# A change to a kernel

A Trainium2 kernel in raw Bass. Each change is traced through the code before it is run; then its result is given, and at the end why.

## The inputs

From the reference program:

~~~python
D_MODEL = 1024
BATCH = 1
SEQ = 512
DEPTH = 1
EPS = 1e-6
ATTN_GROUPS = ((128, 1), (512, 4), (2048, 16))
N_GROUPS = 3
HEADS_PER_GROUP = 8
HEAD_DIM = 64
ATTN_WIDTH = HEADS_PER_GROUP * HEAD_DIM
N_ATTN_HEADS = N_GROUPS * HEADS_PER_GROUP
ATTN_QKV_COLS = N_GROUPS * 3 * ATTN_WIDTH
NUM_BUCKETS = 32
REL_MAX_DISTANCE = 1024
NEG_INF = -1e30
HG_HEADS = 8
HG_DK = D_MODEL // HG_HEADS
HG_DV = D_MODEL // HG_HEADS
HG_WIDTH = HG_HEADS * HG_DV
HG_CHUNK = 32
SPLIT_SIZES = (ATTN_QKV_COLS, ATTN_WIDTH, HG_WIDTH, HG_WIDTH, HG_WIDTH, HG_WIDTH, HG_WIDTH, D_MODEL, D_MODEL)
IN_COLS = ATTN_QKV_COLS + ATTN_WIDTH + 5 * HG_WIDTH + 2 * D_MODEL
DEPTH_2 = 2
GRID_W = 64
CTX_LEN = 256
ROPE_BASE = 10000.0
Q_BLOCK = 128
MLA_HEADS = D_MODEL // 128
MLA_NOPE = 64
MLA_ROPE = 32
MLA_QK = MLA_NOPE + MLA_ROPE
MLA_V = 64
Q_LORA = 3 * D_MODEL // 8
KV_LORA = D_MODEL // 4
MLA_IN = Q_LORA + KV_LORA + MLA_ROPE
CONV_CH = D_MODEL // 2
CONV_K = 31
EVEN_IN = MLA_IN + 2 * CONV_CH
def setup_inputs(seed=0):
    out = dict(first_inputs(seed))
    for name, value in second_inputs(seed + 1).items():
        if name != "x":
            out[name + "_2"] = value
    return out
def setup_inputs(seed=0):
    import zlib
    import numpy as np
    out = dict(_drawn_inputs(seed))
    spreads = {}
    factors = {'norm_w': 3.387,
     'q_norm_w': 8.0,
     'k_norm_w': 8.0,
     'rel_bias': 3.243,
     'lb_fwd': 2.718,
     'lb_bwd': 2.696,
     'hg_norm_w': 6.39,
     'ada_b_2': 3.071,
     'norm1_g_2': 4.514,
     'norm2_g_2': 3.748,
     'mla_q_norm_2': 8.0,
     'mla_w_uq_2': 3.321,
     'mla_kv_norm_2': 8.0,
     'mla_q_g_2': 8.0,
     'mla_k_g_2': 8.0,
     'cv_dw_b_2': 8.0,
     'cv_ln_g_2': 6.342,
     'cv_ln_b_2': 27.902,
     'rw_w2_2': 7.208,
     'rw_a2_2': 3.444,
     'rw_k_k_2': 200.0,
     'rw_k_a_2': 30.043,
     'rw_r_k_2': 3.926,
     'rw_gn_g_2': 64.0,
     'rw_gn_b_2': 200.0,
     'na_q_g_2': 21.482,
     'na_k_g_2': 22.069,
     'na_rpb_2': 25.338,
     'rw_a0_2': 3.941}
    for name, (base, spread) in spreads.items():
        noise = np.random.default_rng([zlib.crc32(name.encode()), seed]).standard_normal(out[name].shape)
        drawn = base * np.exp(spread * noise) if base else spread * noise
        out[name] = jnp.asarray(drawn.astype(out[name].dtype))
    for name, factor in factors.items():
        out[name] = (out[name] * factor).astype(out[name].dtype)
    return out
~~~

## The kernel

This version passes the check below. Parts that the changes do not touch are left out, as marked.

~~~python
from contextlib import ExitStack, contextmanager
import math
import numpy as np
import concourse.bass as bass
from concourse import mybir
F32 = mybir.dt.float32
I32 = mybir.dt.int32
U32 = mybir.dt.uint32
ALU = mybir.AluOpType
ACT = mybir.ActivationFunctionType
AX = mybir.AxisListType
P = 128
D = 1024
KT = D // P
SEQ = 512
CTX = 256
NT = SEQ // P
NC = CTX // P
NX = NT + NC
ALLTOK = SEQ + CTX
# ... lines 21 to 23 left out
BANK = 512
GROUPS = ((128, 1), (512, 4), (2048, 16))
NG = len(GROUPS)
AH = 8
# ... lines 28 to 42 left out
MH, NOPE, ROPE, MV = 8, 64, 32, 64
# ... lines 44 to 46 left out
CONV_CH, CONV_K = D // 2, 31
GRID_W = 64
RH, RN = 8, 64
RD = RH * RN
LORA = 64
RW_IN = 3 * RD + 4 * LORA + 128
NA_H, NA_D, WIN_H, WIN_W = 8, 64, 8, 16
NE = 16
CAP_X = 2 * SEQ // NE
CAP_C = 2 * CTX // NE
class Signal:
    def __init__(self, nc, name):
        self.sem = nc.alloc_semaphore(name)
        self.n = 0
    def one(self):
        self.n += 1
        return 1
    def sixteen(self):
        self.n += 16
        return 16
class Core:
# ... lines 68 to 70 left out
        self.step = Signal(nc, f"step_done_{side}")
        self.landed = Signal(nc, f"data_landed_{side}")
        self.stored = Signal(nc, f"data_stored_{side}")
        self.filled = Signal(nc, f"bank_filled_{side}")
# ... lines 75 to 81 left out
        self.ring = None
        self.bank = banks
        self.emptied_by = []
        self.names = 0
    def settle(self, eng):
        eng.wait_ge(self.step.sem, self.step.n)
        eng.wait_ge(self.landed.sem, self.landed.n)
        eng.wait_ge(self.stored.sem, self.stored.n)
        eng.wait_ge(self.filled.sem, self.filled.n)
        eng.wait_ge(self.emptied_v.sem, self.emptied_v.n)
        eng.wait_ge(self.emptied_s.sem, self.emptied_s.n)
    def load(self, dst, src):
        q = self.nc.sync
        q.wait_ge(self.step.sem, self.step.n)
        q.wait_ge(self.stored.sem, self.stored.n)
        q.wait_ge(self.filled.sem, self.filled.n)
        q.wait_ge(self.emptied_v.sem, self.emptied_v.n)
        q.wait_ge(self.emptied_s.sem, self.emptied_s.n)
        q.dma_start(dst, src, allow_slow_non_contiguous=True).then_inc(self.landed.sem, self.landed.sixteen())
    def store(self, dst, src):
        q = self.nc.sync
        q.wait_ge(self.step.sem, self.step.n)
        q.wait_ge(self.landed.sem, self.landed.n)
        q.wait_ge(self.emptied_v.sem, self.emptied_v.n)
        q.wait_ge(self.emptied_s.sem, self.emptied_s.n)
        q.dma_start(dst, src, allow_slow_non_contiguous=True).then_inc(self.stored.sem, self.stored.sixteen())
    @contextmanager
    def scope(self):
        with ExitStack() as es:
            def sb(name, shape, dt=F32, side=None):
                self.names += 1
                return es.enter_context(self.nc.sbuf_tensor(f"{name}_{self.side[0]}{self.names}", list(shape), dt,
                                                            side=side or self.side))
            yield sb
    def begin(self, banks):
        self.settle(self.nc.tensor)
        self.bank = banks
# ... lines 119 to 122 left out
        for eng in (nc.sync, nc.vector, nc.scalar):
# ... lines 124 to 127 left out
        for eng in (nc.sync, nc.tensor, nc.vector, nc.scalar):
# ... lines 129 to 146 left out
    return bass.AP(ap.tensor, ap.offset, [list(x) for x in ap.ap] + [[0, n]])
# ... lines 148 to 150 left out
def dram(ap, offset, pattern):
    return bass.AP(ap.tensor, ap.offset + offset, [list(x) for x in pattern])
# ... lines 153 to 156 left out
def products(core, n, fill, take, who=None, chunks=0, load=None, last_of=None, first_of=None, ready=False, early=()):
    who = who or (lambda i: "v")
    nc = core.nc
    sp, pe, dve, act = nc.sync, nc.tensor, nc.vector, nc.scalar
# ... lines 161 to 171 left out
    for c, (slot, sem, count) in enumerate(early):
        arrived[first_of(c)] = (sem, count)
        core.slot_free[slot] = f0 + last_of(c) + 1
    for c in range(len(early), chunks):
        slot = core.chunk % 2
        if core.slot_free[slot]:
            sp.wait_ge(core.filled.sem, core.slot_free[slot])
        for ins in load(sp, c, core.ring[slot]):
            ins.then_inc(core.weights[slot].sem, core.weights[slot].sixteen())
        arrived[first_of(c)] = (core.weights[slot].sem, core.weights[slot].n)
        core.slot_free[slot] = f0 + last_of(c) + 1
# ... lines 183 to 189 left out
    for i in range(n):
# ... lines 191 to 194 left out
        fill(pe, i, core.bank[(g0 + i) % nb]).then_inc(core.filled.sem, core.filled.one())
    for i in range(n):
        if who(i) == "v":
            dve.wait_ge(core.filled.sem, f0 + i + 1)
            take(dve, i, core.bank[(g0 + i) % nb]).then_inc(core.emptied_v.sem, core.emptied_v.one())
    for i in range(n):
        if who(i) == "s":
            act.wait_ge(core.filled.sem, f0 + i + 1)
            take(act, i, core.bank[(g0 + i) % nb]).then_inc(core.emptied_s.sem, core.emptied_s.one())
def copy(core, eng, dst, src):
    if eng is core.nc.scalar:
        return eng.activation(dst, src, ACT.Copy)
    return eng.tensor_copy(dst, src)
def turns(i):
    return "v" if i % 2 == 0 else "s"
def weight_load(slot, src, kt, c0, n):
    cols = src.shape[-1]
    return lambda sp: sp.dma_start(slot, dram(src, c0, [[cols, P], [P * cols, kt], [1, n]]))
def rows_of_tile(x):
    return math.prod(x.shape[1:])
def prefetch(core, kt, w, c0, ncols):
    sp, width = core.nc.sync, core.ring[0].shape[2]
    early = []
    for c in range(min(2, -(-ncols // width))):
        slot, n = core.chunk % 2, min(width, ncols - c * width)
        if core.slot_free[slot]:
            sp.wait_ge(core.filled.sem, core.slot_free[slot])
        landed = core.weights[slot]
        weight_load(core.ring[slot][:, :kt, :n], w, kt, c0 + c * width, n)(sp).then_inc(landed.sem, landed.sixteen())
        early.append((slot, landed.sem, landed.n))
        core.chunk += 1
    return early
def dense(core, xT, kt, tokens, w, c0, ncols, take, transposed=False, who=None, width=512, ready=True, tiles=None,
# ... lines 228 to 246 left out
    at, ring = core.chunk - len(early), core.ring
# ... lines 248 to 263 left out
    def load(sp, c, slot):
        n = min(width, ncols - c * width)
        return [weight_load(slot[:, :kt, :n], w, kt, c0 + c * width, n)(sp)]
    products(core, len(groups), fill, taken, who or turns, chunks, load,
             lambda c: last[c], lambda c: first[c], ready, early)
def transposes(core, jobs, ident, scale=None):
# ... lines 270 to 286 left out
def rstd_of(core, ss, n, eps):
    dve, act = core.nc.vector, core.nc.scalar
    step, landed, stored = core.step, core.landed, core.stored
# ... lines 290 to 295 left out
def rms_tokens(core, sb, x, out, nt, n, eps=EPS):
    dve, act = core.nc.vector, core.nc.scalar
    step, landed, stored = core.step, core.landed, core.stored
# ... lines 299 to 307 left out
def rms_heads(core, x, heads, n, gain, scale=1.0):
    dve, act = core.nc.vector, core.nc.scalar
    step, landed, stored = core.step, core.landed, core.stored
# ... lines 311 to 326 left out
def softmax_rows(core, s, rows, n, neg_max, den):
    dve, act = core.nc.vector, core.nc.scalar
    step, landed, stored = core.step, core.landed, core.stored
# ... lines 330 to 348 left out
BIAS_AT = ((0, 384, 1), (384, 256, STRIDE), (640, 256, STRIDE))
# ... lines 350 to 416 left out
def first_norm(core, I, C, X, x_landed, h, hT):
    nc = core.nc
    dve, act = nc.vector, nc.scalar
    step = core.step
    with core.scope() as sb:
# ... lines 422 to 436 left out
        core.nc.tensor.wait_ge(core.landed.sem, core.landed.n)
# ... lines 438 to 447 left out
def first_attention(core, I, C, X, x_landed, hT, ya, scratch):
    nc = core.nc
    dve, act = nc.vector, nc.scalar
    step, landed, stored = core.step, core.landed, core.stored
    NQ = NT * AH
    PAIRS = AH // 2
    with core.scope() as lasting:
# ... lines 455 to 458 left out
        with core.scope() as sb:
            qkT = sb("qkT", [P, NG, 2, PAIRS, SEQ])
            v = sb("v", [P, NG * NT + 1, AW])
            bias = sb("bias", [P, AH, SEQ])
            gain = sb("gain", [P, NG, HD])
            def bias_rows():
                with core.scope() as sb2:
# ... lines 466 to 476 left out
                    def fill(pe, g, bank):
                        at, n, _ = BIAS_AT[g]
                        return pe.matmul(bank[:AH, :n], table[:, g * AH:(g + 1) * AH], onehot[:, at:at + n],
                                         start=True, stop=True)
                    def take(eng, g, bank):
                        at, n, _ = BIAS_AT[g]
# ... lines 483 to 488 left out
            def bias_tiles():
                sp = nc.sync
                sp.wait_ge(stored.sem, stored.n)
                for g in range(NG):
                    at, n, _ = BIAS_AT[g]
                    cols = COLS[g]
                    c0 = at + n // 2 - (P // 2 if g == 0 else 0) - (P - 1)
                    sp.dma_start(bias[:, :, cols], dram(scratch, c0, [[1, P], [REL_N, AH],
                                                                      [1, cols.stop - cols.start]])) \
                        .then_inc(bias_landed.sem, bias_landed.sixteen())
            with core.weight_ring(512):
# ... lines 500 to 502 left out
                with core.scope() as sb2:
# ... lines 504 to 523 left out
                    def turn(u):
                        g, j = units[u]
                        if j:
                            transpose_tokens(core, x[u % 2], qkT[:, g, j], NT, C["ident"])
                            return
                        def fill(pe, i, bank):
                            for t in range(NT):
                                ins = pe.matmul(bank[:, t * P:t * P + P], x[u % 2][:, t, i * P:i * P + P],
                                                flip[:, :], start=True, stop=True)
                            return ins
                        products(core, PAIRS, fill, lambda e, i, bank: copy(core, e, qkT[:, g, j, i, :], bank[:, :]),
                                 turns)
# ... lines 536 to 556 left out
def attention_heads(core, flip, sb, qkT, v, bias, top, den, u):
# ... lines 558 to 570 left out
    def blocks(t):
        a, b, _ = keys(t)
# ... lines 573 to 587 left out
    def scores_dve(h):
        if h >= 2:
            dve.wait_ge(t_filled.sem, (h - 1) * NT)
        for t in range(NT):
            n = h * NT + t
            a, b, _ = keys(t)
# ... lines 594 to 603 left out
    def exp_act(h):
        act.wait_ge(max_ready.sem, h + 1)
        for t in range(NT):
            a, b, _ = keys(t)
# ... lines 608 to 624 left out
    def turned(eng, h, t):
# ... lines 626 to 635 left out
    def turned_dve(h):
        for t in (0, 2):
# ... lines 638 to 640 left out
            turned(dve, h, t).then_inc(t_taken_v.sem, t_taken_v.one())
    def turned_act(h):
        for t in (1, 3):
# ... lines 644 to 646 left out
            turned(act, h, t).then_inc(t_taken_s.sem, t_taken_s.one())
# ... lines 648 to 668 left out
    for eng in (pe, dve, act):
# ... lines 670 to 683 left out
    for eng in (pe, dve, act, nc.sync):
# ... lines 685 to 687 left out
def merge_groups(core, I, C, flip, sb, hT, top, den, u, ya):
    nc = core.nc
    dve, act = nc.vector, nc.scalar
    step = core.step
    PAIRS = AH // 2
    oT = sb("attendedT", [P, PAIRS, SEQ])
    gate = sb("gateT", [P, PAIRS, SEQ])
# ... lines 695 to 711 left out
    with core.weight_ring(512):
# ... lines 713 to 743 left out
        dve.tensor_tensor(oT[:, :, :], oT[:, :, :], gate[:, :, :], ALU.mult).then_inc(step.sem, step.one())
        dense(core, oT, AW // P, SEQ, I["w_proj_a"], 0, D,
              lambda e, tt, col, n, ps: copy(core, e, ya[:, tt, col:col + n], ps), ready=False)
def log_decays(core, I, hT, bounds, z, k, d):
    nc = core.nc
    dve, act = nc.vector, nc.scalar
    step = core.step
    W = core.ring[0].shape[2]
# ... lines 752 to 766 left out
    step = core.step
# ... lines 768 to 788 left out
def gated_recurrence(core, I, C, hT, oT, spare):
    nc = core.nc
    pe, dve, act = nc.tensor, nc.vector, nc.scalar
    step = core.step
    CH = GLA_CHUNK
    NCH = SEQ // CH
# ... lines 795 to 927 left out
def first_block(core, I, C, X, x_landed, scratch, spill, mod_dram):
    nc = core.nc
    dve, act = nc.vector, nc.scalar
    step, landed, stored = core.step, core.landed, core.stored
    with core.scope() as sb:
# ... lines 933 to 938 left out
        with core.scope() as sb2:
            oT = sb2("recurrentT", [P, HH, SEQ])
            with core.beside(6) as other:
                weave(gated_recurrence(core, I, C, hT, oT, X[:, NT:NX, :].rearrange("p t (a b) -> p (t a) b", b=HB * P)),
                      modulation(other, I, C, mod_dram))
            core.load(X[:, NT:NX, :], I["ctx_2"][0].rearrange("(t p) d -> p t d", p=P))
            with core.weight_ring(512):
                with core.scope() as sb3:
# ... lines 947 to 964 left out
                    dense(core, hT, KT, SEQ, I["w_in"], OFF_GB, D,
                          lambda e, ct, t0, n, ps: e.activation(gb[:, ct, t0:t0 + n], ps, ACT.Silu),
                          transposed=True, who=lambda i: "s")
                    core.settle(dve)
                    dve.tensor_tensor(oT[:, :, :], oT[:, :, :], gb[:, :, :], ALU.mult).then_inc(step.sem, step.one())
                with core.scope() as sb3:
                    ya = sb3("attention_out", [P, NT, D])
                    yb = sb3("recurrence_out", [P, NT, D])
                    core.load(ya[:, :, :], spill)
                    dense(core, oT, HH, SEQ, I["w_proj_b"], 0, D,
                          lambda e, tt, col, n, ps: copy(core, e, yb[:, tt, col:col + n], ps), ready=False)
                    g = sb3("gate", [P, NT, D])
                    for off, y in ((OFF_ZGA, ya), (OFF_ZGB, yb)):
                        dense(core, hT, KT, SEQ, I["w_in"], off, D,
                              lambda e, tt, col, n, ps: e.activation(g[:, tt, col:col + n], ps, ACT.Sigmoid),
                              who=lambda i: "s")
                        core.settle(dve)
                        dve.tensor_tensor(y[:, :, :], y[:, :, :], g[:, :, :], ALU.mult).then_inc(step.sem, step.one())
                    dve.wait_ge(step.sem, step.n)
                    dve.tensor_tensor(ya[:, :, :], ya[:, :, :], yb[:, :, :], ALU.add).then_inc(step.sem, step.one())
                    transpose_tokens(core, ya, oT, NT, C["ident"])
                dense(core, oT, KT, SEQ, I["w_out"], 0, D,
                      lambda e, tt, col, n, ps: e.tensor_tensor(X[:, tt, col:col + n], X[:, tt, col:col + n],
                                                                ps, ALU.add), who=lambda i: "v", ready=False)
SH1, SC1, G1, SH2, SC2, G2 = range(6)
MOD = 6 * D
def modulation(core, I, C, mod_dram):
# ... lines 992 to 1005 stand in the diff
        act.activation(rows[:, :], rows[:, :], ACT.Silu).then_inc(step.sem, step.one())
        transposes(core, [(cT[:, :], [rows[:, :]])], C["ident"])
# ... lines 1008 to 1042 stand in the diff
def modulation_columns(core, C, mod_dram, layer, cols):
    with core.scope() as sb:
        rows = sb("mod_rows", [2 * 6 * KT, P])
        core.load(rows[:, :], mod_dram[layer].rearrange("w (j p) -> (w j) p", p=P))
        transposes(core, [(cols, [rows[:, :]])], C["ident"])
def norm_scales(core, cols, norm_g, layer, sc, scale):
    dve = core.nc.vector
    step, landed, stored = core.step, core.landed, core.stored
    with core.scope() as sb:
        g = sb("norm_gain", [P, KT])
        load_columns(core, g[:, :], norm_g, layer * D, KT)
        core.settle(dve)
        dve.tensor_scalar(scale, cols[:, :, sc, :], 1.0, None, ALU.add).then_inc(step.sem, step.one())
        dve.wait_ge(step.sem, step.n)
        dve.tensor_tensor(scale, scale, mid(g[:, :], 2), ALU.mult).then_inc(step.sem, step.one())
def modulated(core, xn, hT, scale, cols, sh, ident, nx=NX):
    jobs = []
    for k in range(KT):
        jobs.append((k, 0, 0, NT))
        if nx > NT:
            jobs.append((k, 1, NT, NX))
    def fill(pe, i, bank):
        k, w, a, b = jobs[i]
        for t in range(a, b):
            ins = pe.transpose(bank[:, (t - a) * P:(t - a) * P + P], xn[:, t, k * P:k * P + P], ident[:, :])
# ... lines 1068 to 1073 left out
def gated_output(core, catT, w, X, mod_dram, layer, tokens):
    dve = core.nc.vector
    step, landed, stored = core.step, core.landed, core.stored
    nt = tokens // P
    with core.scope() as sb:
        y = sb("mixed", [P, nt, D])
        g = sb("gate_rows", [P, 2, D])
        for which in range(2):
            load_rows(core, g[:, which, :], mod_dram, (layer * 2 + which) * MOD + G1 * D, D)
# ... lines 1083 to 1088 left out
def route(core, I, C, X, layer, nx, cols, sel_dram, xs):
    nc = core.nc
    dve, act = nc.vector, nc.scalar
    step, landed, stored = core.step, core.landed, core.stored
    parts = [(0, 0, NT, CAP_X)] + ([(1, NT, NX, CAP_C)] if nx > NT else [])
    with core.scope() as sb:
        xn = sb("normed", [P, nx, D])
        scale = sb("scale", [P, 2, KT])
        rms_tokens(core, sb, X, xn, nx, D)
        norm_scales(core, cols, I["norm2_g_2"], layer, SC2, scale[:, :, :])
        logits = sb("affinity", [P, nx, NE])
        with core.scope() as sb2:
            hT = sb2("hT", [P, KT, nx * P])
            router = sb2("router", [P, KT, NE])
            core.load(router[:, :, :], I["moe_router_2"][layer].rearrange("(k p) e -> p k e", p=P))
            modulated(core, xn, hT, scale, cols, SH2, C["ident"], nx)
            def fill(pe, t, bank):
                for k in range(KT):
                    ins = pe.matmul(bank[:, :NE], hT[:, k, t * P:t * P + P], router[:, k, :],
# ... lines 1108 to 1114 left out
        dve.tensor_tensor(logits[:, :, :], logits[:, :, :], bc(top[:, :], NE), ALU.subtract).then_inc(step.sem, step.one())
# ... lines 1116 to 1122 left out
        dve.tensor_tensor(logits[:, :, :], logits[:, :, :], bc(top[:, :], NE), ALU.mult).then_inc(step.sem, step.one())
# ... lines 1124 to 1127 left out
        gates = sb("gates", [NE, CAP_X + CAP_C])
        index = sb("index", [NE, CAP_X + CAP_C], U32)
        number = sb("number", [NE, CAP_X + CAP_C])
        off = 0
        for w, a, b, cap in parts:
            part = aff[:, a * P:b * P]
            for r in range(off, off + cap, 8):
                core.settle(dve)
                dve.max(gates[:, r:r + 8], part).then_inc(step.sem, step.one())
                dve.wait_ge(step.sem, step.n)
                dve.max_index(index[:, r:r + 8], gates[:, r:r + 8], part).then_inc(step.sem, step.one())
                dve.wait_ge(step.sem, step.n)
                dve.match_replace(part, gates[:, r:r + 8], part, -1.0).then_inc(step.sem, step.one())
            dve.wait_ge(step.sem, step.n)
            dve.tensor_copy(number[:, off:off + cap], index[:, off:off + cap]).then_inc(step.sem, step.one())
# ... lines 1143 to 1145 left out
        with core.scope() as sb2:
# ... lines 1147 to 1149 left out
            for w, a, b, cap in parts:
                with core.scope() as sb3:
# ... lines 1152 to 1158 left out
                    per = n // BANK
# ... lines 1160 to 1173 left out
def experts(core, I, C, X, layer, nx, mod_dram, sel_dram, xs, sums):
    nc = core.nc
    with_ctx = nx > NT
    S = CAP_X + (CAP_C if with_ctx else 0)
    RING = 6
    HALF = D // 2
    sem = [Signal(nc, f"expert_weights_{layer}_{r}") for r in range(RING)]
    hid_filled, silu_done, hid_done = (Signal(nc, f"{n}_{layer}") for n in ("hidden_filled", "silu_done", "hidden_done"))
    out_filled, out_taken = (Signal(nc, f"{n}_{layer}") for n in ("out_filled", "out_taken"))
    scattered_x, scattered_c = (Signal(nc, f"{n}_{layer}") for n in ("rows_added", "context_rows_added"))
    with core.scope() as sb:
        ring = [sb("expert_weights", [P, KT, HALF]) for _ in range(RING)]
        hid = sb("hidden", [P, 2, KT, S])
        act_out = sb("silu", [P, 3, S])
        ys = sb("outputs", [CAP_X, 2, D])
        ysc = sb("context_outputs", [CAP_C, 2, D])
        g2 = sb("gate_rows", [S, D])
        gate = sb("gates", [S, NE])
        num = sb("numbers", [CAP_X, 2, NE])
        idx = sb("row_numbers", [CAP_X, 2, NE], U32)
        for w in range(2 if with_ctx else 1):
# ... lines 1195 to 1199 left out
            nc.vector.tensor_copy(idx[0:cap, w, :], num[0:cap, w, :]).then_inc(core.step.sem, core.step.one())
        names = ("moe_w1_2", "moe_w3_2")
        plan = [(names[m % 2], m // 2) for m in range(4)] + [("moe_w2_2", m) for m in range(2)]
        GRP = 8
        with nc.Block() as block:
            @block.sync
            def _(sp):
                core.settle(sp)
                for n in range(6 * NE):
                    e, m = n // 6, n % 6
                    if n >= RING:
                        if m < 4:
                            sp.wait_ge(hid_filled.sem, (e - 1) * GRP + (m // 2 + 1) * 4)
                        else:
                            sp.wait_ge(out_filled.sem, (e - 1) * 2 + m - 3)
                    name, h = plan[m]
                    src = I[name][layer, e]
                    eng_ins = sp.dma_start(ring[n % RING][:, :, :], dram(src, h * HALF, [[D, P], [P * D, KT], [1, HALF]]))
                    eng_ins.then_inc(sem[n % RING].sem, sem[n % RING].sixteen())
            def landed(pe, e, m):
# ... lines 1220 to 1222 left out
            def _(pe):
                core.settle(pe)
                def hidden(e):
                    for f in range(GRP):
                        h, g = f // 4, e * GRP + f
                        if f % 4 == 0:
                            landed(pe, e, 2 * h)
                            landed(pe, e, 2 * h + 1)
                        if g >= 3:
                            pe.wait_ge(hid_done.sem, g - 2)
                        bank = core.bank[g % 3]
                        for m in range(2):
                            w = ring[(e * 6 + 2 * h + m) % RING]
                            for k in range(KT):
                                ins = pe.matmul(bank[:, m * 256:m * 256 + S], w[:, k, (f % 4) * P:(f % 4) * P + P],
                                                xs[:, k, e, 0:S], start=k == 0, stop=k == KT - 1)
                        ins.then_inc(hid_filled.sem, hid_filled.one())
                def output(e):
                    pe.wait_ge(hid_done.sem, (e + 1) * GRP)
                    for h in range(2):
                        landed(pe, e, 4 + h)
                        g = 2 * e + h
                        if g >= 2:
                            pe.wait_ge(out_taken.sem, g - 1)
                        w = ring[(e * 6 + 4 + h) % RING]
                        for f in range(KT):
                            ins = pe.matmul(core.bank[3 + h][:S, :], hid[:, e % 2, f, :], w[:, f, :],
                                            start=f == 0, stop=f == KT - 1)
                        ins.then_inc(out_filled.sem, out_filled.one())
                for e in range(NE):
                    hidden(e)
                    output(e)
            @block.scalar
            def _(act):
                core.settle(act)
                for g in range(NE * GRP):
                    act.wait_ge(hid_filled.sem, g + 1)
                    if g >= 3:
                        act.wait_ge(hid_done.sem, g - 2)
                    act.activation(act_out[:, g % 3, :], core.bank[g % 3][:, 0:S], ACT.Silu).then_inc(silu_done.sem, silu_done.one())
            @block.vector
            def _(dve):
                core.settle(dve)
                def hidden(e):
                    for f in range(GRP):
                        g = e * GRP + f
                        if e >= 2 and f == 0:
                            dve.wait_ge(out_filled.sem, 2 * (e - 1))
                        dve.wait_ge(silu_done.sem, g + 1)
                        dve.tensor_tensor(hid[:, e % 2, f, :], act_out[:, g % 3, :],
                                                      core.bank[g % 3][:, 256:256 + S], ALU.mult).then_inc(hid_done.sem, hid_done.one())
                def output(e):
                    if e >= 2:
                        dve.wait_ge(scattered_x.sem, 16 * (e - 1))
                        if with_ctx:
                            dve.wait_ge(scattered_c.sem, 16 * (e - 1))
                    for h in range(2):
                        s = slice(h * HALF, h * HALF + HALF)
                        bank = core.bank[3 + h]
                        dve.wait_ge(out_filled.sem, 2 * e + h + 1)
                        ins = dve.scalar_tensor_tensor(out=ys[:, e % 2, s], in0=bank[0:CAP_X, :],
                                                       scalar=gate[0:CAP_X, e:e + 1], in1=g2[0:CAP_X, s],
                                                       op0=ALU.mult, op1=ALU.mult)
                        if with_ctx:
                            ins = dve.scalar_tensor_tensor(out=ysc[:, e % 2, s], in0=bank[CAP_X:S, :],
                                                           scalar=gate[CAP_X:S, e:e + 1], in1=g2[CAP_X:S, s],
                                                           op0=ALU.mult, op1=ALU.mult)
                        ins.then_inc(out_taken.sem, out_taken.one())
                for e in range(NE):
                    hidden(e)
                    output(e)
            @block.gpsimd
            def _(pool):
                core.settle(pool)
                for e in range(NE):
                    pool.wait_ge(out_taken.sem, 2 * e + 2)
                    if e:
                        pool.wait_ge(scattered_x.sem, 16 * e)
                    pool.indirect_dma_start(
                        out=sums[0], out_offset=bass.IndirectOffsetOnAxis(ap=idx[0:CAP_X, 0, e:e + 1], axis=0),
                        in_=ys[:, e % 2, :], in_offset=None, compute_op=ALU.add) \
                        .then_inc(scattered_x.sem, scattered_x.sixteen())
                    if with_ctx:
                        if e:
                            pool.wait_ge(scattered_c.sem, 16 * e)
                        pool.indirect_dma_start(
                            out=sums[1], out_offset=bass.IndirectOffsetOnAxis(ap=idx[0:CAP_C, 1, e:e + 1], axis=0),
                            in_=ysc[:, e % 2, :], in_offset=None, compute_op=ALU.add) \
                            .then_inc(scattered_c.sem, scattered_c.sixteen())
        for eng in (nc.sync, nc.vector):
            eng.wait_ge(scattered_x.sem, scattered_x.n)
            eng.wait_ge(scattered_c.sem, scattered_c.n)
# ... lines 1315 to 1320 stand in the diff
        core.store(sums[1].rearrange("(t p) d -> p t d", p=P), X[:, NT:nx, :])
    with core.scope() as sb:
        xs = sb("expert_tokensT", [P, KT, NE, CAP_X + (CAP_C if nx > NT else 0)])
        with core.scope() as sb2:
# ... lines 1325 to 1331 stand in the diff
    step, landed, stored = core.step, core.landed, core.stored
    CT = CONV_CH // P
    PAD = (CONV_K - 1) // 2
    AT_C = SEQ + 2 * PAD
    WIDE = AT_C + CTX + 2 * PAD
    OUT = AT_C + CTX
    SPANS = ((0, 0, SEQ), (AT_C, SEQ, CTX))
    with core.scope() as sb:
        conv = sb("convolved", [P, CT, OUT])
        taps = sb("taps", [P, CT, CONV_K])
        cols = sb("ln_and_bias", [P, 3, CT])
        for j, name in enumerate(("cv_dw_b_2", "cv_ln_g_2", "cv_ln_b_2")):
            load_columns(core, cols[:, j, :], I[name], 0, CT)
        with core.scope() as sb2:
            rows = sb2("tap_rows", [CONV_K, CONV_CH])
            core.load(rows[:, :], I["cv_dw_w_2"][0])
            transposes(core, [(taps[:, :, :].rearrange("p c k -> p (c k)"),
                               [rows[:, c * P:c * P + P] for c in range(CT)])], C["ident"])
            h = sb2("padded", [P, CT, WIDE])
            gate = sb2("gate", [P, CT, ALLTOK])
            core.settle(dve)
            dve.memset(h[:, :, :], 0.0).then_inc(step.sem, step.one())
            def take(e, ct, t0, n, ps):
                if ct < CT:
                    at = PAD + (0 if t0 == 0 else AT_C)
                    return copy(core, e, h[:, ct, at:at + n], ps)
                return e.activation(gate[:, ct - CT, t0:t0 + n], ps, ACT.Sigmoid)
# ... lines 1359 to 1361 left out
            for a, b, n in SPANS:
                s = h[:, :, a + PAD:a + PAD + n]
                core.settle(dve)
                dve.tensor_tensor(s, s, gate[:, :, b:b + n], ALU.mult).then_inc(step.sem, step.one())
# ... lines 1366 to 1378 left out
        with core.scope() as sb2:
# ... lines 1380 to 1383 left out
            def total(src):
                def fill(pe, i, bank):
                    a, _, n = SPANS[i]
# ... lines 1387 to 1402 left out
            for c in range(CT):
                for a, b, n in SPANS:
                    act.wait_ge(step.sem, step.n)
                    act.activation(outT[:, c, b:b + n], conv[:, c, a:a + n], ACT.Silu,
                                    scale=cols[:, 1, c:c + 1], bias=cols[:, 2, c:c + 1]).then_inc(step.sem, step.one())
def rope(core, sb, x, tables):
    dve = core.nc.vector
    step, landed, stored = core.step, core.landed, core.stored
    half, q = ROPE // 2, ROPE // 4
    turned = sb("turned", [P, MH, ROPE])
    for t in range(NT):
# ... lines 1414 to 1423 left out
        dve.tensor_tensor(xt, xt, turned[:, :, :], ALU.add).then_inc(step.sem, step.one())
def latent_attention(core, I, C, um, outT):
    nc = core.nc
    dve, act = nc.vector, nc.scalar
    step, landed, stored = core.step, core.landed, core.stored
# ... lines 1429 to 1530 left out
RCT = RD // P
# ... lines 1532 to 1537 left out
NCH = P // CH
def at_tile(t):
    return t * P if t < NT else CTX_AT + (t - NT) * P
def rwkv_inputs(core, I, C, hT, U):
    nc = core.nc
    dve, act = nc.vector, nc.scalar
    step, landed, stored = core.step, core.landed, core.stored
    with core.scope() as sb:
        wide = sb("padded", [P, U_TILES, U_WIDE + 2])
        taps = sb("taps", [P, U_TILES, SHIFT_K])
        rows = sb("tap_rows", [SHIFT_K, RW_IN])
# ... lines 1549 to 1573 left out
SHIFT_K = 3
# ... lines 1575 to 1577 left out
        dst, lhs, rhs, add = jobs[i // 2]
# ... lines 1579 to 1583 left out
        dst, lhs, rhs, add = jobs[i // 2]
# ... lines 1585 to 1592 left out
def grams(core, jobs):
    def fill(pe, i, bank):
        lhs, rhs, _ = jobs[i // 2]
# ... lines 1596 to 1608 left out
def rwkv_direction(core, d, C, U, kkT, vnat, ups, cols, consts, mats, Y):
    nc = core.nc
    dve, act = nc.vector, nc.scalar
    step, landed, stored = core.step, core.landed, core.stored
    w2, a2, w0, a0c = ups
    col = cols
    masks, tri, one_pair = consts
    L, Wc, Wx, Wi, A, kf, bn, kn, S, edge, B, Q, R, Lo, N2, two = mats
# ... lines 1617 to 1624 left out
    dve.memset(S[:, 0], 0.0).then_inc(step.sem, step.one())
    for rnd, tt in enumerate(([4, 5, 0, 1, 2, 3], [5, 4, 3, 2, 1, 0])[d]):
# ... lines 1627 to 1695 left out
        dve.tensor_tensor(Q, B, mid(C["ident"][:, :], RH), ALU.add).then_inc(step.sem, step.one())
# ... lines 1697 to 1740 left out
        if rnd:
            core.settle(dve)
            dve.tensor_copy(S[:, 0], S[:, NCH]).then_inc(step.sem, step.one())
# ... lines 1744 to 1786 left out
def rwkv(core, I, C, U, room, Y, Y_b):
    nc = core.nc
    dve, act = nc.vector, nc.scalar
    step, landed, stored = core.step, core.landed, core.stored
    with core.scope() as sb:
        kkT = sb("kkT", [P, RCT, U_WIDE])
        vnat = sb("values", [P, NX, RD])
        w2 = sb("decay_up", [P, RD])
# ... lines 1795 to 1815 left out
        dve.tensor_tensor(one_pair[:, 0, :, :], mid(C["ident"][:, 0:RN], RCT),
                           mid(C["ident"][:, RN:P], RCT), ALU.add).then_inc(step.sem, step.one())
# ... lines 1818 to 1840 left out
        with core.scope() as sb2:
            lines = []
            with core.beside() as beside:
                for d, line in enumerate((core, beside)):
# ... lines 1845 to 1847 left out
                    S = sb2("states", [P, NCH + 1, RCT, RN])
                    edge = sb2("chunk_decay", [P, NCH, RCT])
                    B, Q, R = (room[:, 2 * i + d, :].rearrange("p (m n) -> p m n", n=P) for i in range(3))
# ... lines 1851 to 1857 left out
        with core.scope() as sb2:
            stat = sb2("statistic", [P, RCT, SEQ])
            sq = sb2("squares", [P, RCT, SEQ])
            g2 = sb2("gate_up", [P, RD])
# ... lines 1862 to 1882 left out
def neighbourhood(core, I, C, hT, outT):
    nc = core.nc
    dve, act = nc.vector, nc.scalar
    step, landed, stored = core.step, core.landed, core.stored
    W = NA_H * NA_D
    SPAN = 14
    with core.scope() as sb:
# ... lines 1890 to 1909 left out
        bias = sb("bias", [P, SPAN, GRID_W])
# ... lines 1911 to 1914 left out
        for h in range(NA_H):
# ... lines 1916 to 1918 left out
            dve.tensor_tensor(bias[:, :, :], bias[:, :, :], mid(window[:, :], SPAN), ALU.add).then_inc(step.sem, step.one())
# ... lines 1920 to 1970 left out
def program(nc, I, out):
    core = Core(nc, [nc.alloc_psum_tensor(f"bank{i}", [P, BANK], F32) for i in range(8)])
    core.other = Core(nc, [], "right")
    mod_dram = nc.dram_tensor("modulation", (2, 2, MOD), F32).ap()
    sel_dram = nc.dram_tensor("selection", (4, NE * CAP_X), F32).ap()
    bias_dram = nc.dram_tensor("bias_of_distance", (AH, REL_N), F32).ap()
    spill = nc.dram_tensor("rows_spilled", (P, NX, D), F32).ap()
    ident = nc.alloc_sbuf_tensor("identity", [P, P], F32)
    ones = nc.alloc_sbuf_tensor("ones", [P, 2, P], F32)
    X = nc.alloc_sbuf_tensor("rows", [P, NX, D], F32)
    C = {"ident": ident, "ones": ones}
    x_landed = [Signal(nc, f"rows_landed_{t}") for t in range(NT)]
    for t in range(NT):
        nc.sync.dma_start(X[:, t, :], I["x"][0, t * P:t * P + P, :]).then_inc(x_landed[t].sem, x_landed[t].sixteen())
# ... lines 1985 to 1987 left out
    sums = [nc.dram_tensor(name, (rows, D), F32).ap() for name, rows in (("row_sums", SEQ), ("context_sums", CTX))]
# ... lines 1989 to 2000 left out
    arrays, I = {}, {}
# ... lines 2002 to 2007 left out
        I[name] = nc.dram_tensor(f"in_{name}", a.shape, mybir.dt.from_np(a.dtype), kind="ExternalInput").ap()
# ... lines 2009 to 2012 left out
~~~

## The check

Each version is built for the chip and then run in the instruction-level simulator with its race detector on. The run must end, and the outputs must be finite and agree with the reference within bounds. A version can fail by a data race, a semaphore race, a deadlock, NaN or inf, wrong values, a read of memory that it has not written, or a refusal by the build. The simulator fills memory that was never written with NaN and refuses most reads of bytes that still belong to an earlier tile.

## Change 1, to the kernel above

~~~diff
--- before.py
+++ after.py
@@ -992,14 +992,16 @@
     nc = core.nc
     sp, pe, dve, act = nc.sync, nc.tensor, nc.vector, nc.scalar
     step, filled, emptied, landed = core.step, core.filled, core.emptied_v, core.weights
-    W = BANK // 2
+    TILES, STRIP, DEEP = 4, P // 4, 1
+    W = TILES * BANK
     per = MOD // W
+    turns_of_block = KT // DEEP
+    blocks = 2 * per
     with core.scope() as sb:
         rows = sb("conditions", [2 * KT, P])
         cT = sb("conditionsT", [P, 2 * KT])
-        slot = [sb("ada_weights", [P, KT, W]) for _ in range(2)]
-        bias = sb("ada_bias", [2, 2, W])
-        mod = sb("mod", [2, 2, W])
+        slot = [sb("ada_weights", [P, DEEP, W]) for _ in range(2)]
+        mod = sb("bias_then_mod", [P, 2, BANK])
         core.load(rows[0:KT, :], I["c_2"].rearrange("b (k p) -> (b k) p", p=P))
         core.load(rows[KT:2 * KT, :], I["c_ctx_2"].rearrange("(k p) -> k p", p=P))
         core.settle(act)
@@ -1008,35 +1010,54 @@
         cv = cT[:, :].rearrange("p (w k) -> p k w", w=2)
         core.settle(pe)
         core.settle(dve)
-        at_f, at_e = filled.n, emptied.n
+        core.settle(sp)
+        at_e = emptied.n
+        used = Signal(nc, "modulation_weights_used")
+        biases = Signal(nc, "modulation_bias_landed")
         kept = [Signal(nc, f"modulation_kept_{i}") for i in range(2)]
         def load(i):
+            block, part = i // turns_of_block, i % turns_of_block
             if i >= 2:
-                sp.wait_ge(emptied.sem, at_e + i - 1)
-            weight_load(slot[i % 2][:, :, :], I["ada_w_2"][i // per], KT, i % per * W, W)(sp) \
+                sp.wait_ge(used.sem, i - 1)
+            sp.dma_start(slot[i % 2][:, :, :],
+                         dram(I["ada_w_2"][block // per], part * DEEP * P * MOD + block % per * W,
+                              [[MOD, P], [P * MOD, DEEP], [1, W]])) \
                 .then_inc(landed[i % 2].sem, landed[i % 2].sixteen())
-            sp.dma_start(bias[:, i % 2, :], dram(I["ada_b_2"], i * W, [[0, 2], [1, W]])) \
-                .then_inc(landed[i % 2].sem, landed[i % 2].sixteen())
+            if part == 0:
+                if block >= 2:
+                    sp.wait_ge(kept[block % 2].sem, kept[block % 2].n)
+                for q in range(TILES):
+                    sp.dma_start(mod[q * STRIP:q * STRIP + 2, block % 2, :],
+                                 dram(I["ada_b_2"], block * W + q * BANK, [[0, 2], [1, BANK]])) \
+                        .then_inc(biases.sem, biases.sixteen())
         load(0)
         load(1)
-        for i in range(2 * per):
+        for i in range(blocks * turns_of_block):
             yield True
+            block, part = i // turns_of_block, i % turns_of_block
+            bank = core.bank[block % 2]
             pe.wait_ge(landed[i % 2].sem, landed[i % 2].n)
-            if i >= 2:
-                pe.wait_ge(emptied.sem, at_e + i - 1)
-            for k in range(KT):
-                ins = pe.matmul(core.bank[i % 2][:2, :W], cv[:, k, :], slot[i % 2][:, k, :], start=k == 0, stop=k == KT - 1)
-            ins.then_inc(filled.sem, filled.one())
-            dve.wait_ge(filled.sem, at_f + i + 1)
-            dve.wait_ge(landed[i % 2].sem, landed[i % 2].n)
-            if i >= 2:
-                dve.wait_ge(kept[i % 2].sem, kept[i % 2].n)
-            dve.tensor_tensor(mod[:, i % 2, :], core.bank[i % 2][:2, :W], bias[:, i % 2, :], ALU.add) \
-                .then_inc(emptied.sem, emptied.one())
-            sp.wait_ge(emptied.sem, at_e + i + 1)
-            sp.dma_start(mod_dram[i // per, :, i % per * W:i % per * W + W], mod[:, i % 2, :]) \
-                .then_inc(kept[i % 2].sem, kept[i % 2].sixteen())
-            if i + 2 < 2 * per:
+            if block >= 2 and part == 0:
+                pe.wait_ge(emptied.sem, at_e + TILES * (block - 1))
+            for j in range(DEEP):
+                k = part * DEEP + j
+                for q in range(TILES):
+                    ins = pe.matmul(bank[q * STRIP:q * STRIP + 2, :], cv[:, k, :],
+                                    slot[i % 2][:, j, q * BANK:q * BANK + BANK], start=k == 0, stop=k == KT - 1)
+            ins.then_inc(used.sem, used.one())
+            if part == turns_of_block - 1:
+                dve.wait_ge(used.sem, used.n)
+                dve.wait_ge(biases.sem, 16 * TILES * (block + 1))
+                for q in range(TILES):
+                    mine = slice(q * STRIP, q * STRIP + 2)
+                    dve.tensor_tensor(mod[mine, block % 2, :], bank[mine, :], mod[mine, block % 2, :], ALU.add) \
+                        .then_inc(emptied.sem, emptied.one())
+                sp.wait_ge(emptied.sem, at_e + TILES * (block + 1))
+                for q in range(TILES):
+                    sp.dma_start(mod_dram[block // per, :, block % per * W + q * BANK:block % per * W + (q + 1) * BANK],
+                                 mod[q * STRIP:q * STRIP + 2, block % 2, :]) \
+                        .then_inc(kept[block % 2].sem, kept[block % 2].sixteen())
+            if i + 2 < blocks * turns_of_block:
                 load(i + 2)
         for i in range(2):
             sp.wait_ge(kept[i].sem, kept[i].n)
@@ -1315,6 +1336,145 @@
         if with_ctx:
             core.load(X[:, 0:NT, :], sums[0].rearrange("(t p) d -> p t d", p=P))
             core.load(X[:, NT:nx, :], sums[1].rearrange("(t p) d -> p t d", p=P))
+def experts_in_tiles(core, I, C, layer, mod_dram, sel_dram, xs, sums):
+    nc = core.nc
+    S = CAP_X
+    HALF = D // 2
+    PAIRS = 4
+    ring = []
+    sem = [Signal(nc, f"expert_weights_{layer}_{r}") for r in range(2 * PAIRS)]
+    used = Signal(nc, f"pair_summed_{layer}")
+    silu_done, hid_done = (Signal(nc, f"{n}_{layer}") for n in ("silu_done", "hidden_done"))
+    turned, copied = (Signal(nc, f"{n}_{layer}") for n in ("hidden_turned", "hidden_copied"))
+    out_taken = Signal(nc, f"out_taken_{layer}")
+    scattered = Signal(nc, f"rows_added_{layer}")
+    plan = [("w1", 0), ("w3", 0)]
+    for e in range(NE):
+        plan += ([("w1", e + 1), ("w3", e + 1)] if e + 1 < NE else []) + [("w2", e)]
+    place = {what: i for i, what in enumerate(plan)}
+    names = {"w1": "moe_w1_2", "w3": "moe_w3_2", "w2": "moe_w2_2"}
+    with core.scope() as sb:
+        ring = [sb("expert_weights", [P, KT, HALF]) for _ in range(2 * PAIRS)]
+        silu = sb("silu", [P, 2, HALF])
+        hid = sb("hidden", [P, 2, HALF])
+        hidT = sb("hiddenT", [P, 2, HALF])
+        ys = sb("outputs", [P, 2, HALF])
+        g2 = sb("gate_rows", [P, HALF])
+        gate = sb("gates", [P, NE])
+        num = sb("numbers", [P, NE])
+        idx = sb("row_numbers", [P, NE], U32)
+        for m in range(2):
+            a = m * S
+            core.load(g2[a:a + S, :], dram(mod_dram, layer * 2 * MOD + G2 * D + m * HALF, [[0, S], [1, HALF]]))
+            core.load(gate[a:a + S, :], dram(sel_dram, 2 * NE * CAP_X, [[1, S], [S, NE]]))
+            core.load(num[a:a + S, :], dram(sel_dram, 0, [[1, S], [S, NE]]))
+        core.settle(nc.vector)
+        for m in range(2):
+            nc.vector.tensor_scalar(num[m * S:m * S + S, :], num[m * S:m * S + S, :], 2.0, float(m), ALU.mult, ALU.add) \
+                .then_inc(core.step.sem, core.step.one())
+        nc.vector.wait_ge(core.step.sem, core.step.n)
+        nc.vector.tensor_copy(idx[:, :], num[:, :]).then_inc(core.step.sem, core.step.one())
+        half_rows = sums.rearrange("t (m c) -> (t m) c", m=2)
+        with nc.Block() as block:
+            @block.sync
+            def _(sp):
+                core.settle(sp)
+                for i, (what, e) in enumerate(plan):
+                    if i >= PAIRS:
+                        sp.wait_ge(used.sem, i - PAIRS + 1)
+                    for h in range(2):
+                        r = 2 * (i % PAIRS) + h
+                        sp.dma_start(ring[r][:, :, :], dram(I[names[what]][layer, e], h * HALF,
+                                                            [[D, P], [P * D, KT], [1, HALF]])) \
+                            .then_inc(sem[r].sem, sem[r].sixteen())
+            @block.tensor
+            def _(pe):
+                core.settle(pe)
+                def both(what, e, bank, rows):
+                    i = place[what, e]
+                    for h in range(2):
+                        pe.wait_ge(sem[2 * (i % PAIRS) + h].sem, 16 * (i // PAIRS + 1))
+                    for k in range(KT):
+                        for h in range(2):
+                            ins = pe.matmul(bank[h * S:h * S + S, :], rows(k), ring[2 * (i % PAIRS) + h][:, k, :],
+                                            start=k == 0, stop=k == KT - 1)
+                    ins.then_inc(used.sem, used.one())
+                def hidden(what, e):
+                    if e >= 2:
+                        pe.wait_ge(hid_done.sem, e - 1)
+                    both(what, e, core.bank[("w1", "w3").index(what) * 2 + e % 2], lambda k: xs[:, k, e, 0:S])
+                def turn(e):
+                    pe.wait_ge(hid_done.sem, e + 1)
+                    if e:
+                        pe.wait_ge(copied.sem, e)
+                    for c in range(4):
+                        ins = pe.transpose(core.bank[4][:, c * P:c * P + P], hid[:, e % 2, c * P:c * P + P],
+                                           C["ident"][:, :])
+                    ins.then_inc(turned.sem, turned.one())
+                def output(e):
+                    pe.wait_ge(copied.sem, e + 1)
+                    if e >= 2:
+                        pe.wait_ge(out_taken.sem, e - 1)
+                    both("w2", e, core.bank[5 + e % 2],
+                         lambda f: hidT[:, e % 2, f % 4 * P + f // 4 * S:f % 4 * P + f // 4 * S + S])
+                hidden("w1", 0)
+                hidden("w3", 0)
+                for e in range(NE):
+                    if e + 1 < NE:
+                        hidden("w1", e + 1)
+                    turn(e)
+                    if e + 1 < NE:
+                        hidden("w3", e + 1)
+                    output(e)
+            @block.scalar
+            def _(act):
+                core.settle(act)
+                def gated(e):
+                    act.wait_ge(used.sem, place["w1", e] + 1)
+                    if e >= 2:
+                        act.wait_ge(hid_done.sem, e - 1)
+                    act.activation(silu[:, e % 2, :], core.bank[e % 2][:, :], ACT.Silu).then_inc(silu_done.sem, silu_done.one())
+                gated(0)
+                for e in range(NE):
+                    if e + 1 < NE:
+                        gated(e + 1)
+                    act.wait_ge(turned.sem, e + 1)
+                    if e >= 2:
+                        act.wait_ge(used.sem, place["w2", e - 2] + 1)
+                    act.copy(hidT[:, e % 2, :], core.bank[4][:, :]).then_inc(copied.sem, copied.one())
+            @block.vector
+            def _(dve):
+                core.settle(dve)
+                def hidden(e):
+                    dve.wait_ge(used.sem, place["w3", e] + 1)
+                    dve.wait_ge(silu_done.sem, e + 1)
+                    if e >= 2:
+                        dve.wait_ge(turned.sem, e - 1)
+                    dve.tensor_tensor(hid[:, e % 2, :], silu[:, e % 2, :], core.bank[2 + e % 2][:, :], ALU.mult) \
+                        .then_inc(hid_done.sem, hid_done.one())
+                hidden(0)
+                for e in range(NE):
+                    if e + 1 < NE:
+                        hidden(e + 1)
+                    dve.wait_ge(used.sem, place["w2", e] + 1)
+                    if e >= 2:
+                        dve.wait_ge(scattered.sem, 16 * (e - 1))
+                    dve.scalar_tensor_tensor(out=ys[:, e % 2, :], in0=core.bank[5 + e % 2][:, :], scalar=gate[:, e:e + 1],
+                                             in1=g2[:, :], op0=ALU.mult, op1=ALU.mult) \
+                        .then_inc(out_taken.sem, out_taken.one())
+            @block.gpsimd
+            def _(pool):
+                core.settle(pool)
+                for e in range(NE):
+                    pool.wait_ge(out_taken.sem, e + 1)
+                    if e:
+                        pool.wait_ge(scattered.sem, 16 * e)
+                    pool.indirect_dma_start(
+                        out=half_rows, out_offset=bass.IndirectOffsetOnAxis(ap=idx[:, e:e + 1], axis=0),
+                        in_=ys[:, e % 2, :], in_offset=None, compute_op=ALU.add) \
+                        .then_inc(scattered.sem, scattered.sixteen())
+        for eng in (nc.sync, nc.vector):
+            eng.wait_ge(scattered.sem, scattered.n)
 def feed_forward(core, I, C, X, layer, nx, mod_dram, sel_dram, sums):
     core.store(sums[0].rearrange("(t p) d -> p t d", p=P), X[:, 0:NT, :])
     if nx > NT:
@@ -1325,7 +1485,10 @@
             cols = sb2("mod_columns", [P, 2, 6, KT])
             modulation_columns(core, C, mod_dram, layer, cols[:, :, :, :].rearrange("p w j k -> p (w j k)"))
             route(core, I, C, X, layer, nx, cols, sel_dram, xs)
-        experts(core, I, C, X, layer, nx, mod_dram, sel_dram, xs, sums)
+        if nx > NT:
+            experts(core, I, C, X, layer, nx, mod_dram, sel_dram, xs, sums)
+        else:
+            experts_in_tiles(core, I, C, layer, mod_dram, sel_dram, xs, sums[0])
 def conformer(core, I, C, hT, outT):
     nc = core.nc
     dve, act = nc.vector, nc.scalar
~~~

### Trace

1. The diff, hunk by hunk.
 - `modulation` setup: `TILES, STRIP, DEEP = 4, P // 4, 1`, so W = 2048, per = 3, blocks = 6, 8 turns per block. `slot` becomes [P,1,2048], and `bias`/`mod` become one `mod` [P,2,512].
 - `modulation` loop: new signals `used` and `biases`. `kept` and `emptied` now count four per block. Four 2-row strips are used in banks block%2.
 - New `experts_in_tiles`: 8 weight slots, banks 0 to 6, and new signals.
 - `feed_forward`: layers with nx == NT take the new function.

2. Modulation indices. Weight offset is `part * DEEP * P * MOD + block % per * W`, row step MOD. Block 0 part 0 reads rows 0..127, columns 0..2047. Block 4 part 3 reads layer 1, rows 384..511, columns 2048..4095. Block 5 part 7 reads rows 896..1023, columns 4096..6143, the end. Bias offset `block * W + q * BANK` crosses layers correctly because 3 * 2048 = MOD. Store columns match. The trip count is 48, as before (24 * 2). Closed.

3. PSUM in modulation. Outputs start at partitions 0, 32, 64 and 96 of one bank. Does `start=k == 0` of strip 1 wipe strip 0's partial sum? The Trainium skill's PSUM page gives the zero region as the bank times the quadrants written, and groups in different quadrants are independent. Each strip has its own quadrant. The stationary operand has 2 columns, the moving operand 512, and one fp32 bank takes 512. Closed.

4. Weight slots. `load(i)` waits `used` >= i - 1. The last reader of slot i%2 is trip i-2, which raises `used` to i - 1. Trip 2 waits 1, trip 25 waits 24, trip 47 waits 46. Each slot has its own `landed[i % 2]`, and the next load on that slot follows the matmuls that waited for the previous one. PE waits `at_e + TILES * (block - 1)`: block 2 waits for 4, the additions of block 0. Closed.

5. `mod` as bias and result. The DVE addition takes one PSUM and one SBUF input at the same start partition, and writes the same SBUF bytes. Only the two rows of each strip are read, and the bias DMAs write both. Bias for block b is issued in `load(8b)`, called in trip 8b - 2. For b = 2 (trip 14), stores of block 0 were emitted in trip 7, so `kept[0].n` is 64 and all four must land. Block 2's stores come only after that wait, so `kept` is unambiguous. Closed.

6. `biases`: one semaphore for both `mod` slots. Writer: `.then_inc(biases.sem, biases.sixteen())`, four times per block. Waiter: `dve.wait_ge(biases.sem, 16 * TILES * (block + 1))`, in part 7. Can other increments meet it?
 - Block 0: bias DMAs issued in `load(0)`, count 64.
 - Trip 6 calls `load(8)`: block 1, part 0. SP waits `used` >= 7, issues the weights, skips the `kept` wait because block 1 < 2, and issues four more bias DMAs, bringing the issued total to 128.
 - Trip 7: DVE waits `used` >= 8, then `biases` >= 64.
 So when DVE stands at 64, eight DMAs may be in flight, and the count may be a mixture of block 0 and block 1.

7. Is there a wait that orders block 0's biases before block 1's issue? SP waits only `used` >= 7 for it. The matmuls wait only `landed[...]` of weights; none waits `biases`. The wait `emptied >= at_e + 4` that would prove it is emitted in trip 7, after the DMAs of trip 6. In the middle, block 3's biases are issued in trip 22 and block 4's in trip 30, while block 3's DVE wait for 256 is emitted in trip 31. SP's `emptied` wait in trip 23 proves only blocks up to 2. For b = 5 no later bias exists, so the last wait is exact. The first five waits are not.

8. Could queue order rescue step 7? Both groups are on SP. The Trainium skill's DMA page says completion is not FIFO per issuing engine, and that two DMAs in flight on one semaphore can satisfy a wait before the first has fully landed. A [2,512] transfer uses k = 2, and 14 counts arrive at once. The same page makes an increment strongly ordered after earlier writes of that engine, and the 16-engine weight DMA of trip 1 follows block 0's biases. That could save the bytes on silicon, but it is not a semaphore wait between the two bias groups. A detector that follows waits and increments has no edge. The finding stands: a count of 64 is meetable by different increments. The exact model of the detector stays uncertain.

9. `experts_in_tiles` order. `plan` is w1_0, w3_0, w1_1, w3_1, w2_0, w1_2, ... w2_15, 48 entries. PE issues w1_{e+1}, turn e, w3_{e+1}, output e, the same order, so `used` equals place + 1. SP waits `used` >= i - 3 for pair i%4: entry 4 waits 1, entry 47 waits 44. Each slot has its own semaphore, reloaded only after use. Closed.

10. Hand run for deadlock. PE does w1_0, w3_0, w1_1 and waits `hid_done` 1. ACT gives silu 0 after `used` 1, and DVE gives hid 0 after `used` 2. Turn 0 runs, w3_1 runs, ACT already has gated(1) at `used` 3 and copies, output 0 runs. At e = 8, w1_9 waits `hid_done` 8, turn 8 waits 9, and DVE hidden(9) needs w3_9, which follows turn 8 without needing hid 9. At e = 15 no next hidden is asked for. No cycle.

11. Slot reuse. `hid` e waits `turned` e - 1; `silu` e waits `hid_done` e - 1; `hidT` e waits w2 of e - 2; bank 4 waits `copied` e; banks 5 and 6 wait `out_taken` e - 1. `ys` e waits `scattered` 16(e - 1), and Pool issues scatter e only after 16e, so that count, unlike `biases`, is exact.

12. Layout. hid row h*64+s, column c*128+p is feature h*512 + c*128 + p. After the transposes it sits at column c*128 + h*64 + s, and the slice `f % 4 * P + f // 4 * S` with f = 4h + c reads it. Row 2t + m of `half_rows` is half m of token t; the 128 indices are unique if an expert's tokens are. How `sel_dram` is filled is left out.

13. Space in bytes: ring 131072, silu/hid/hidT/ys 16384, g2 2048, gate/num/idx 192, xs 32768, X 24576, identity and ones 1536: 208576 against about 212800. It fits by about 4200 for the printed tiles.

14. Ranking. The experts rewrite closes. The `biases` semaphore is met first, in the early modulation, and exists in every schedule as a missing edge; stale bias values would be only its possible consequence. Forecast: a semaphore race at the DVE wait on `biases`, with a pass left open in case the detector takes the queue's order as enough.

Verdict before the run: it fails with a semaphore race (chance of passing: 36 in 100).

### Result

The version failed with a semaphore race.

~~~text
SemaphoreRace: DVE (I-3526) waits for semaphore $136 modulation_bias_landed >= 64, which can be met by SP (I-2868) (incremented it to 16), SP (I-2869) (incremented it to 32), SP (I-2870) (incremented it to 48), SP (I-2871) (incremented it to 64) and also by SP (I-3481) (incremented it to 80), SP (I-3482) (incremented it to 96), SP (I-3483) (incremented it to 112), SP (I-3484) (incremented it to 128): on hardware the wait may pass after either.
~~~

## Trying a fix

Steps 6 and 7 found it. DVE (I-3526) is block 0's wait for 64. I-2868 to I-2871 are its four bias DMAs, and I-3481 to I-3484, reaching 128, are block 1's, issued in trip 6 with no wait between the groups. A count per `mod` slot suffices, since `kept` and `emptied` already order each slot's next refill.

~~~diff
--- before.py
+++ after.py
@@ -1014,5 +1014,5 @@
         at_e = emptied.n
         used = Signal(nc, "modulation_weights_used")
-        biases = Signal(nc, "modulation_bias_landed")
+        biases = [Signal(nc, f"modulation_bias_landed_{i}") for i in range(2)]
         kept = [Signal(nc, f"modulation_kept_{i}") for i in range(2)]
         def load(i):
@@ -1030,5 +1030,5 @@
                     sp.dma_start(mod[q * STRIP:q * STRIP + 2, block % 2, :],
                                  dram(I["ada_b_2"], block * W + q * BANK, [[0, 2], [1, BANK]])) \
-                        .then_inc(biases.sem, biases.sixteen())
+                        .then_inc(biases[block % 2].sem, biases[block % 2].sixteen())
         load(0)
         load(1)
@@ -1048,5 +1048,5 @@
             if part == turns_of_block - 1:
                 dve.wait_ge(used.sem, used.n)
-                dve.wait_ge(biases.sem, 16 * TILES * (block + 1))
+                dve.wait_ge(biases[block % 2].sem, 16 * TILES * (block // 2 + 1))
                 for q in range(TILES):
                     mine = slice(q * STRIP, q * STRIP + 2)
~~~

Blocks 0, 2 and 4 count to 64, 128 and 192 on one semaphore, and blocks 1, 3 and 5 on the other. Block b + 2's biases follow the `kept` wait, whose stores follow block b's additions and so its bias wait. Every count is then exact. One more semaphore is allocated, with no SBUF. The remaining risk is a fault in `experts_in_tiles`, which the early stop hid: its scatter over half rows, or left-out lines. Chance of passing: 80 in 100.

The patched version passed the check.

The run confirms the split semaphores in the simulator; the patched version was not run on a chip. The patch cures the reported race and adds no order: block 1's biases are still issued in trip 6. The cause's "no wait between the groups" is false: `sp.wait_ge(used.sem, i - 1)` stands between them, but no bias wait feeds that `used` >= 7. It gives up no overlap, only one more semaphore. No other printed place needs the mend.

## Why change 1 failed

The rule that decides is point (a) of waits for at least a count: an uncounted increment is safe if ordered after the wait or after the increments that the wait counts, and here, by the edges that the detector follows, it is ordered after neither. The Trainium skill's DMA page advises one semaphore per in-flight slot, not one per stream. The old kernel put biases on `landed[i % 2]`, one per slot, and reloaded only after `emptied`.

On a chip the bytes look safe (not run). The same page says an engine's increment lands after all its earlier writes. Weight DMAs of 128 partitions use all 16 engines, and `used` >= 7 implies that those issued after block 0's biases landed. The message's "may pass after either" is thus stricter than that page.

The trace in hindsight. Steps 6 and 7 decided it, and both hold for the edges that the detector follows. Step 4 misnames its examples: 2, 25 and 47 are the numbers of the loads, each called two trips earlier; its counts are right. The result settles the doubt of steps 8 and 14 for this case: here the detector does not accept the engines' write order as an edge for the wait on `biases`. Step 8's reading for silicon remains an inference. The patched version's pass supports steps 9 to 13 in the simulator only; step 12 left the filling of `sel_dram` open. No second fault showed.

To carry over. When a prefetch moves ahead of the wait for the previous transfer, check whether both transfers increment the same semaphore. If the later increments are ordered neither after the wait on the earlier count nor after the increments that it counts, one mend is to give each buffer slot its own semaphore, and check that reuse of a slot follows its wait.
